# A change to a kernel

A Trainium2 kernel in Tile. Each change is traced through the code before it is run; then its result is given, and at the end why.

## The inputs

From the reference program:

~~~python
D_MODEL = 1024
BATCH = 1
SEQ = 256
DEPTH = 1
D_MIX = 512
N_BRANCH = 3
GLA_HEADS = 4
GLA_DK = 64
GLA_DV = 128
GLA_RANK = 16
GLA_TAU = 16.0
GLA_CHUNK = 64
POOL_WINDOWS = (2, 4, 8, 16)
POOL_GROUPS = 4
POOL_GC = D_MIX // POOL_GROUPS
MOBA_HEADS = 8
MOBA_DH = D_MIX // MOBA_HEADS
MOBA_BLOCK = 256
MOBA_TOPK = 3
MOBA_QBLOCK = 128
D_FF = -(-8 * D_MODEL // (3 * 256)) * 256
EPS = 1e-6
NEG = -1e30
IN_SIZES = (GLA_HEADS * GLA_DK, GLA_HEADS * GLA_DK, GLA_HEADS * GLA_DV, GLA_RANK,
            GLA_HEADS * GLA_DV, D_MIX, D_MIX, D_MIX, D_MIX, N_BRANCH * D_MODEL)
D_IN = sum(IN_SIZES)
D_FF_2 = 2816
HEAD_DIM = 64
NSA_HEADS = 8
NSA_KV_GROUPS = 2
NSA_HPG = NSA_HEADS // NSA_KV_GROUPS
CMP_BLOCK = 32
CMP_STRIDE = 16
CMP_HIDDEN = 256
SEL_BLOCK = 64
SEL_TOP_N = 16
SEL_Q_BLOCK = 64
WINDOW = 512
WIN_Q_BLOCK = 128
FOX_HEADS = 8
FOX_Q_BLOCK = 128
MEM_LEN = 256
MEM_HEADS = 4
MEM_HEAD_DIM = D_MODEL // MEM_HEADS
NUM_BUCKETS = 32
MAX_DISTANCE = 128
RMS_EPS = 1e-6
def setup_inputs(seed=0):
    out = dict(first_inputs(seed))
    for name, value in second_inputs(seed + 1).items():
        if name != "x":
            out[name + "_2"] = value
    return out
def setup_inputs(seed=0):
    import zlib
    import numpy as np
    out = dict(_drawn_inputs(seed))
    spreads = {}
    factors = {'gla_b_g': 2.933,
     'ffn1_norm_2': 8.0,
     'mix_norm_2': 8.0,
     'cmp_pos_k_2': 8.0,
     'cmp_pos_v_2': 3.42,
     'mem_q_norm_2': 8.0,
     'mem_kv_norm_2': 8.0,
     'ffn2_norm_2': 23.991,
     'final_norm_2': 8.378}
    for name, (base, spread) in spreads.items():
        noise = np.random.default_rng([zlib.crc32(name.encode()), seed]).standard_normal(out[name].shape)
        drawn = base * np.exp(spread * noise) if base else spread * noise
        out[name] = __import__('jax').numpy.asarray(drawn.astype(out[name].dtype))
    for name, factor in factors.items():
        out[name] = (out[name] * factor).astype(out[name].dtype)
    return out
~~~

## The kernel

This version passes the check below. Parts that the changes do not touch are left out, as marked.

~~~python
from contextlib import ExitStack
import numpy as np
import concourse.bacc as bacc
import concourse.bass as bass
import concourse.tile as tile
from concourse import mybir
from concourse.bass_utils import run_bass_kernel_spmd
F32 = mybir.dt.float32
F32R = mybir.dt.float32r
U32 = mybir.dt.uint32
AF = mybir.ActivationFunctionType
OP = mybir.AluOpType
AX = mybir.AxisListType
PSUM = bass.MemoryType.PSUM
T = 256
D = 1024
KD = D // 128
# ... lines 18 to 20 left out
WT = 2080
WB = 7
GLA_SLOTS = (128, 1, 2, 4, 8, 16, 32, 64, 129)
NCMP = 15
# ... lines 25 to 30 left out
def shape_constants():
# ... lines 32 to 62 left out
    cols = np.concatenate([np.arange(128), np.arange(256)])[None, :]
# ... lines 64 to 68 left out
    ohr = np.zeros((33, 384), f)
    dist = 255 - y
    ohr[t5_bucket(dist), y] = dist >= 0
    ohr[32] = np.where(dist < 0, NEG, 0)
    c["oh_tok"] = ohr
    xx = np.arange(512)
    dist = xx - 256
    ohb = np.zeros((33, 512), f)
    ohb[t5_bucket(dist), xx] = dist >= 0
    ohb[32] = np.where(dist < 0, NEG, 0)
    c["oh_cmp"] = ohb
    tt = (np.arange(2)[None, :, None] * 128 + p[:, None, None])
# ... lines 81 to 86 stand in the diff
    return c
def build(nc, tc, I, out, stop=None, taps=None):
    es = ExitStack()
    with es:
        _build(nc, tc, I, out, es, stop, taps or {})
def _build(nc, tc, I, out, es, stop, taps):
    P = lambda name, bufs=1, **kw: es.enter_context(tc.tile_pool(name=name, bufs=bufs, **kw))
    wp = P("w")
    cp = P("c")
    xp = P("x")
    hp = P("h")
    sm = P("s")
    pacc = P("pacc", space=PSUM)
    psc = P("psc", space=PSUM)
    dp = P("dram", space=bass.MemoryType.DRAM)
    mm = nc.tensor.matmul
    vec, act, pool = nc.vector, nc.scalar, nc.gpsimd
# ... lines 104 to 106 left out
    def dram2(x):
        return x[0] if len(x.shape) == 3 else x
    def bcast(x, n, off=0, parts=128):
        return bass.AP(tensor=x.tensor, offset=x.offset + off, ap=[[0, parts], [1, n]])
    ident = cp.tile([128, 128], F32, name="ident")
    half = cp.tile([128, 1], F32, name="half")
    one = cp.tile([128, 1], F32, name="one")
    vec.memset(half, -0.5)
# ... lines 115 to 132 stand in the diff
            m = na * b
            H = wp.tile([128, WT // 2], F32R, name="wh", tag="wh", bufs=WB)
            L = wp.tile([128, WT // 2], F32R, name="wl", tag="wl", bufs=WB)
            r = raw[:, a0 * b:a0 * b + m]
            views = [(H[:, :m], L[:, :m], r)]
            if pairs:
                hv, lv = [w[:, :m].rearrange("p (a j g d) -> p a j g d", a=na, j=4, g=2) for w in (H, L)]
                rv = r.rearrange("p (a g j d) -> p a g j d", a=na, g=2, j=4)
                views = [(hv[:, :, :, g], lv[:, :, :, g], rv[:, :, g]) for g in range(2)]
            for hv, lv, rv in views:
                act.activation(hv, rv, AF.Copy)
                vec.tensor_tensor(lv, rv, hv.bitcast(F32), op=OP.subtract)
            parts.append((a0, na, H[:, :m].rearrange("p (a b) -> p a b", a=na),
                          L[:, :m].rearrange("p (a b) -> p a b", a=na)))
        return parts
    def wsubs(w, c0, n, K=KD, pairs=False):
        w = dram2(w)
        ks = min(K, WT // n)
        if K % ks:
            ks = K // 2
        v = w.rearrange("(k p) n -> p k n", p=128)
        return [(k0 + a0, na, H, L) for k0 in range(0, K, ks)
                for a0, na, H, L in split(v[:, k0:k0 + ks, c0:c0 + n], ks, n, pairs)]
    def mm3(ps, lh, ll, rh, rl, first, last):
        mm(ps, lh, rh, start=first, stop=False)
        mm(ps, lh, rl, start=False, stop=False)
        mm(ps, ll, rh, start=False, stop=last)
    def acc(n=512):
        return pacc.tile([128, 512], F32, name="acc", tag="acc", bufs=4)
    def tok_half(subs, n, hT, t, off=0):
        ps = acc()
        hH, hL = hT
        tot = sum(s[1] for s in subs)
        ts = slice(t * 128, t * 128 + 128)
        for k0, ks, H, L in subs:
# ... lines 168 to 172 left out
    def tok(w, c0, n, hT, evac, K=KD, subs=None):
        subs = subs or wsubs(w, c0, n, K)
        for t in range(2):
            evac(t, tok_half(subs, n, hT, t))
        return subs
    def stat(subs, sel, hT):
        ps = acc()
        hH, hL = hT
        tot = sum(s[1] for s in subs)
        for k0, ks, H, L in subs:
            for k in range(ks):
                kk = k0 + k
                mm3(ps[:, :256], sel(H[:, k]), sel(L[:, k]), hH[:, kk, :], hL[:, kk, :], kk == 0, kk == tot - 1)
        return ps[:, :256]
    def cols(j):
        return lambda w: w[:, j * 128:j * 128 + 128]
# ... lines 189 to 192 left out
        pool.tensor_tensor(r2, r, half.to_broadcast([128, m]), op=OP.pow)
        return r2
    def hl_from(ps, H, L, scale=None):
        if scale is None:
            act.activation(H, ps, AF.Copy)
            vec.tensor_tensor(L, ps, H.bitcast(F32), op=OP.subtract)
        else:
            act.activation(H, ps, AF.Copy, scale=scale)
            vec.scalar_tensor_tensor(L, ps, scale, H.bitcast(F32), op0=OP.mult, op1=OP.subtract)
    def tp_bank():
        return psc.tile([128, 512], F32, name="tp", tag="tp", bufs=2)
    def transposed(src, t, H, L, k0=0, scale=None):
        n = src.shape[-1] // 128
# ... lines 206 to 215 stand in the diff
    def small_T(ap, n):
        return (ap.tile([128, 4, T], F32R, name="oH", tag="oT", bufs=n),
                ap.tile([128, 4, T], F32R, name="oL", tag="oT", bufs=n))
    def junk(shape, name):
        return sm.tile(shape, F32, name=name, tag="junk", bufs=3)
    def wide(name):
        return hp.tile([128, 2, D], F32, name=name, tag="h8", bufs=4)
    def norm_half(src, nw, t, hT):
        sq = junk([128, D], "sq")
        ss = sm.tile([128, 1], F32, name="ss", tag="ss", bufs=4)
        act.activation(sq, src, AF.Square, accum_out=ss)
        r = rstd_of(ss, D)
        y = junk([128, D], "y")
        vec.scalar_tensor_tensor(y, src, r, nw, op0=OP.mult, op1=OP.mult)
        transposed(y, t, hT[0], hT[1])
    def norm_hT(src, nw):
        hT = hT_tiles()
        for t in range(2):
            norm_half(src[:, t], nw, t, hT)
        return hT
    def post_norm(t, ps, nw):
        ss = sm.tile([128, 2], F32, name="ss2", tag="ss2", bufs=4)
        for c in range(2):
            jk = junk([128, 512], "jk")
            act.activation(jk, ps[c], AF.Square, accum_out=ss[:, c:c + 1])
        s1 = sm.tile([128, 1], F32, name="s1", tag="ss", bufs=4)
        vec.tensor_tensor(s1, ss[:, 0:1], ss[:, 1:2], op=OP.add)
        r = rstd_of(s1, D)
        y = junk([128, D], "py")
        for c in range(2):
            cs = slice(c * 512, c * 512 + 512)
            vec.scalar_tensor_tensor(y[:, cs], ps[c], r, nw[:, cs], op0=OP.mult, op1=OP.mult)
# ... lines 248 to 258 stand in the diff
                H = fp.tile([128, nk, T], F32R, name="pH%d" % c0)
                L = fp.tile([128, nk, T], F32R, name="pL%d" % c0)
                pT.append((H, L))
                sg = wsubs(wg, c0, n)
# ... lines 263 to 281 stand in the diff
            s0 = 0
            for gsz in groups:
                subs = [(2 * s + a0, na, H, L) for s in range(s0, s0 + gsz)
                        for a0, na, H, L in split(v[:, 2 * s:2 * s + 2, :], 2, D)]
                s0 += gsz
                for t in range(2):
                    ts = slice(t * 128, t * 128 + 128)
                    for c in range(2):
                        cs = slice(c * 512, c * 512 + 512)
                        for k0, ks, H, L in subs:
                            for k in range(ks):
                                kk = k0 + k
# ... lines 294 to 299 stand in the diff
        ps = [[None, None], [None, None]]
        subs = [wsubs(w, c * 512, 512) for c in range(2)]
        for c in range(2):
            for t in range(2):
                ps[t][c] = tok_half(subs[c], 512, hT, t)
        for t in range(2):
            post(t, ps[t])
    def add_half(scale):
        def post(t, ps):
            for c in range(2):
                cs = slice(c * 512, c * 512 + 512)
                vec.scalar_tensor_tensor(x[:, t, cs], ps[c], scale, x[:, t, cs], op0=OP.mult, op1=OP.add)
        return post
    def heads_attn(ap, q, k, v, bias, n=8):
        o = [acc(), acc()]
        sums = ap.tile([128, 2, 8], F32, name="sums", tag="sums", bufs=2)
        for h in range(n):
# ... lines 317 to 322 left out
            nm = ap.tile([128, 2], F32, name="nm", tag="nm", bufs=3)
# ... lines 324 to 327 left out
            tp = tp_bank()
# ... lines 329 to 338 left out
            mm(o[1][:, hs], pT[:, 256:384], v(1, h), start=False, stop=True)
        return o, sums
    def log_sigmoid(ap, z, n, tag):
        m = junk([128, 2, n], "lsm")
        vec.scalar_tensor_tensor(m, z, -1.0, z, op0=OP.mult, op1=OP.min)
        act.activation(m, m, AF.Exp)
        act.activation(m, m, AF.Ln, bias=one)
        vec.scalar_tensor_tensor(m, z, 0.0, m, op0=OP.min, op1=OP.subtract)
        return m
    def gated(ap, m, th, y, first):
        if first:
            vec.scalar_tensor_tensor(m, th, 1.0, y, op0=OP.add, op1=OP.mult)
        else:
            tmp = junk([128, 512], "gtmp")
            vec.scalar_tensor_tensor(tmp, th, 1.0, y, op0=OP.add, op1=OP.mult)
            pool.tensor_tensor(m, m, tmp, op=OP.add)
    def block1_mixer():
        hT = norm_hT(x, nw0)
        w_in = I["w_in"]
        with tc.tile_pool(name="b1", bufs=1) as ap, ExitStack() as gs:
            gp = gs.enter_context(tc.tile_pool(name="b1g", bufs=1))
            lev_f = wp.tile([128, WT], F32, name="levf", tag="raw", bufs=3)[:, :9 * 128]
            nc.gpsimd.dma_start(lev_f, I["levels"])
# ... lines 362 to 378 stand in the diff
            ps = stat(sub, cols(0), hT)
            vec.tensor_copy(g1[0:16], ps[0:16])
            z = junk([128, 2, 256], "z")
            for t in range(2):
                ps = psc.tile([128, 512], F32, name="lg", tag="tp", bufs=2)
                mm(ps[:, :256], g1[:, t * 128:t * 128 + 128], wg2, start=True, stop=True)
                act.activation(z[:, t], ps[:, :256], AF.Copy)
            g = log_sigmoid(gp, z, 256, "g")
            gH = gp.tile([128, 2, 256], F32R, name="gH")
            gL = gp.tile([128, 2, 256], F32R, name="gL")
            hl_from(g, gH, gL)
            gq = gp.tile([128, 2, T], F32, name="gq")
            gk = gp.tile([128, 2, T], F32, name="gk")
            sub = wsubs(w_in, 0, 512)
# ... lines 393 to 399 left out
            def ev(t, ps):
                act.activation(gv[:, t], ps, AF.Copy)
            tok(w_in, 512, 512, hT, ev)
            AT = gp.tile([128, 4, 3, 128], F32, name="AT")
            for j in range(2):
                f = wide("f").rearrange("p a (s t) -> p a s t", s=8)
                for t in range(2):
                    for c in range(2):
# ... lines 408 to 411 left out
                        act.activation(f[:, t, c * 4:c * 4 + 4].rearrange("p s t -> p (s t)"), ps, AF.Exp,
                                       scale=1.0 / 16.0)
# ... lines 414 to 419 left out
                for e in range(2):
                    h = 2 * j + e
                    rs = slice(e * 64, e * 64 + 64)
                    dg = psc.tile([128, 512], F32, name="dg", tag="sc", bufs=2)
                    for t in range(2):
                        ts = slice(t * 128, t * 128 + 128)
# ... lines 426 to 430 left out
                    for t in range(2):
                        lp = psc.tile([128, 512], F32, name="lp", tag="sc", bufs=2)
                        for i in range(7):
                            m = 1 << i
                            sl = i + (1 if t == 0 else 0)
                            up = f[rs, t, sl].rearrange("p (b u m) -> p b u m", u=2, m=m)[:, :, 1, :]
                            mm(lp[:, i * 64:i * 64 + 64], kf[rs, t, sl], up, start=True, stop=True)
# ... lines 438 to 442 left out
            sr = gp.tile([128, 2, 512], F32, name="sr")
            def ev(t, ps):
                th = junk([128, 512], "th")
                act.activation(th, ps, AF.Tanh, scale=0.5)
                vec.scalar_tensor_tensor(sr[:, t], th, 1.0, ps, op0=OP.add, op1=OP.mult)
# ... lines 448 to 454 stand in the diff
                    hs = slice(h * 128, h * 128 + 128)
                    if t == 0:
                        mm(o[:, hs], AT[:, h, 0], gv[:, 0, hs], start=True, stop=True)
                    else:
                        mm(o[:, hs], AT[:, h, 2], gv[:, 0, hs], start=True, stop=False)
                        mm(o[:, hs], AT[:, h, 1], gv[:, 1, hs], start=False, stop=True)
                sq = junk([128, 4, 128], "osq")
                act.activation(sq.rearrange("p h d -> p (h d)"), o, AF.Square)
                ss = gp.tile([128, 4], F32, name="gss", tag="gss", bufs=2)
                vec.tensor_reduce(ss, sq, axis=AX.X, op=OP.add)
                r = rstd_of(ss, 128, 4)
                ya = junk([128, 512], "ya")
                for h in range(4):
                    hs = slice(h * 128, h * 128 + 128)
                    vec.scalar_tensor_tensor(ya[:, hs], o[:, hs], r[:, h:h + 1], sr[:, t, hs], op0=OP.mult,
# ... lines 470 to 477 stand in the diff
            nc.gpsimd.dma_start(band, I["band"].rearrange("p (g n) -> p g n", g=4))
            nc.gpsimd.dma_start(pw, I["pool_w"][0].rearrange("g c d -> c g d"))
            psl = bp.tile([128, 4], F32, name="psl")
            with nc.allow_non_contiguous_dma("small vector"):
                nc.gpsimd.dma_start(psl, I["pool_scale"][0].rearrange("(g p) -> p g", p=128))
            u = junk([128, 2, 512], "u")
# ... lines 484 to 490 stand in the diff
                mm(ps[:, 0:256], u[:, 0, cs], band[:, g, 0:256], start=True, stop=False)
                mm(ps[:, 128:256], u[:, 1, cs], band[:, g, 256:384], start=False, stop=True)
                pg = junk([128, 256], "pg")
                vec.tensor_copy(pg, ps[:, 0:256])
                ps2 = psc.tile([128, 512], F32, name="pl2", tag="tp", bufs=2)
                mm(ps2[:, 0:256], pw[:, g], pg, start=True, stop=True)
                hl_from(ps2[:, 0:256], ob[0][:, g], ob[1][:, g], psl[:, g:g + 1])
            mq = bp.tile([128, 4, T], F32, name="mq")
            mk = bp.tile([128, 4, T], F32, name="mk")
            sub = wsubs(w_in, 2064, 512)
            for j in range(4):
                ps = stat(sub, cols(j), hT)
                act.activation(mq[:, j], ps, AF.Copy, scale=0.125)
            sub = wsubs(w_in, 2576, 512)
            for j in range(4):
                ps = stat(sub, cols(j), hT)
                vec.tensor_copy(mk[:, j], ps)
            mv = bp.tile([128, 2, 512], F32, name="mv")
            def ev(t, ps):
                act.activation(mv[:, t], ps, AF.Copy)
            tok(w_in, 3088, 512, hT, ev)
            def bias(h, s, sc):
                vec.scalar_tensor_tensor(s, dist, -(2.0 ** -(h + 1)), sc[:, :384], op0=OP.mult, op1=OP.add)
            rs = lambda h: slice((h % 2) * 64, (h % 2) * 64 + 64)
            o, sums = heads_attn(bp, lambda h: mq[rs(h), h // 2], lambda h: mk[rs(h), h // 2],
# ... lines 516 to 522 stand in the diff
                                  rc[:, t, :, None].to_broadcast([128, 8, 64]), op=OP.mult)
# ... lines 524 to 552 stand in the diff
            nc.gpsimd.dma_start(tb[0:32], I["rel_bias_table_2"])
            oht = junk([33, 384], "oht")
            nc.gpsimd.dma_start(oht, I["oh_tok"])
            ohc = junk([33, 512], "ohc")
            nc.gpsimd.dma_start(ohc, I["oh_cmp"])
            dr = dp.tile([8, 128, 384], F32, name="dr")
            db = dp.tile([8, 512], F32, name="db")
            for oh, n in ((oht, 384), (ohc, 512)):
                ps = tp_bank()
                mm(ps[0:8, :n], tb, oh, start=True, stop=True)
                rr = junk([8, 512], "rr")
                vec.tensor_copy(rr[:, :n], ps[0:8, :n])
                if n == 384:
# ... lines 566 to 572 stand in the diff
            for h in range(8):
                nc.gpsimd.dma_start(bT[h * 15:h * 15 + 15],
                                    bass.AP(tensor=db.tensor, offset=db.offset + h * 512 + 1,
                                            ap=[[16, NCMP], [1, 256]]))
# ... lines 577 to 579 left out
            for t in range(2):
                ps = tp_bank()
                mm(ps[:, 0:120], bT[:, t * 128:t * 128 + 128], flip, start=True, stop=True)
                vec.tensor_copy(bcm[:, t], ps[:, 0:120])
            cmask = bp.tile([128, 2, NCMP], F32, name="cmask")
            nc.gpsimd.dma_start(cmask, I["cmp_mask"].rearrange("p (t c) -> p t c", t=2))
            chead = bp.tile([120, 8], F32, name="chead")
            nc.gpsimd.dma_start(chead, I["cmp_head"])
            crep = bp.tile([NCMP, 120], F32, name="crep")
# ... lines 589 to 595 stand in the diff
                ps = stat(sub, cols(j), hT)
                pv = ps.rearrange("p (t r) -> p r t", r=2)
                vec.tensor_copy(kv2[0:64, 0], pv[0:64, 0])
                act.activation(tmp[0:64, 1], pv[0:64, 1], AF.Copy)
                act.activation(tmp[64:128, 0], pv[64:128, 0], AF.Copy)
                vec.tensor_copy(kv2[64:128, 1], pv[64:128, 1])
                nc.gpsimd.dma_start(kv2[64:128, 0], tmp[0:64, 1])
                nc.gpsimd.dma_start(kv2[0:64, 1], tmp[64:128, 0])
# ... lines 604 to 615 stand in the diff
            sub = wsubs(w, 0, 512, pairs=True)
            for j in range(4):
                ps = stat(sub, cols(j), hT)
                act.activation(qn[:, j], ps, AF.Copy, scale=0.125)
            sub = wsubs(w, 896, 408)
            kw_ = bp.tile([128, T], F32, name="kw_")
            vec.tensor_copy(kw_, stat(sub, cols(1), hT))
            vsw = bp.tile([128, 2, 384], F32, name="vsw")
            gth = bp.tile([128, 2, 24], F32, name="gth")
            def ev(t, ps):
                act.activation(vsw[:, t], ps[:, 0:384], AF.Copy)
                act.activation(gth[:, t], ps[:, 384:408], AF.Tanh, scale=0.5)
# ... lines 628 to 649 stand in the diff
                vec.tensor_tensor(h3, hx, hx, op=OP.mult)
                vec.tensor_scalar(h3, h3, 0.044715, 1.0, op0=OP.mult, op1=OP.add)
                vec.tensor_tensor(h3, h3, hx, op=OP.mult)
                act.activation(h3, h3, AF.Tanh, scale=float(np.sqrt(2.0 / np.pi)))
                vec.tensor_scalar(hx, hx, 0.5, None, op0=OP.mult)
                vec.scalar_tensor_tensor(hid.rearrange("p m g c -> p m (g c)"), h3, 1.0, hx, op0=OP.add, op1=OP.mult)
                ps = tp_bank()
                for g in range(2):
                    for m in range(2):
                        if nm == "k":
                            mm(ps[g * 64:g * 64 + 64, 0:NCMP], w2[:, m], hid[:, m, g], start=m == 0, stop=m == 1)
# ... lines 661 to 675 left out
            on = bp.tile([128, 2, 512], F32, name="on")
            h8 = lambda a: a.rearrange("p (h d) -> p h d", h=8)
            def combine(i, t, o, sums, first):
# ... lines 679 to 686 left out
                else:
                    tmp = junk([128, 512], "ctmp")
                    vec.tensor_tensor(h8(tmp), h8(o), fb, op=OP.mult)
                    pool.tensor_tensor(on[:, t], on[:, t], tmp, op=OP.add)
            for t in range(2):
                ts = slice(t * 128, t * 128 + 128)
# ... lines 693 to 709 left out
                tp = tp_bank()
# ... lines 711 to 717 left out
            def bias(h, s, sc):
                vec.tensor_tensor(s[:, 0:128], sc[:, 0:128], Tz[:, h, 128:256], op=OP.add)
                vec.tensor_tensor(s[:, 128:384], sc[:, 128:384], Tz[:, h], op=OP.add)
            for i, (kk, v0) in enumerate(((ks_, 0), (kw_, 256))):
                o, sums = heads_attn(bp, lambda h: qn[grow(h), h % 4], lambda h: kk[grow(h)],
                                     lambda s, h: vsw[:, s, v0 + (h // 4) * 64:v0 + (h // 4) * 64 + 64], bias)
                for t in range(2):
                    combine(1 + i, t, o[t], sums[:, t], False)
            oa = small_T(ap, 4)
# ... lines 727 to 732 stand in the diff
            nc.gpsimd.dma_start(tri, I["tri"])
            causal = bp.tile([128, 128], F32, name="causal")
            nc.gpsimd.dma_start(causal, I["causal"])
            bfg = bp.tile([128, 8], F32, name="bfg")
            nc.gpsimd.dma_start(bfg, bcast(I["mix_b_forget_2"], 8))
            qf = bp.tile([128, 4, T], F32, name="qf")
            kf = bp.tile([128, 4, T], F32, name="kf2")
            vf = bp.tile([128, 2, 512], F32, name="vf")
            fz = bp.tile([128, 2, 8], F32, name="fz")
            sub = wsubs(w, 2328 + 260, 260)
            def ev(t, ps):
                act.activation(vf[:, t, 260:512], ps[:, 0:252], AF.Copy)
                vec.tensor_tensor(fz[:, t], ps[:, 252:260], bfg, op=OP.add)
# ... lines 746 to 766 left out
            def ev(t, ps):
                act.activation(vf[:, t, 0:260], ps[:, 0:260], AF.Copy)
            tok(w, 2328, 260, hT, ev)
            sub = wsubs(w, 1304, 512)
            for j in range(4):
                act.activation(qf[:, j], stat(sub, cols(j), hT), AF.Copy, scale=0.125)
            sub = wsubs(w, 1816, 512)
            for j in range(4):
                vec.tensor_copy(kf[:, j], stat(sub, cols(j), hT))
            def bias(h, s, sc):
                vec.scalar_tensor_tensor(s[:, 0:128], sc[:, 0:128], ct[:, 0, h:h + 1], fb[:, h, 0:128], op0=OP.add,
                                         op1=OP.add)
                vec.scalar_tensor_tensor(s[:, 128:384], sc[:, 128:384], ct[:, 1, h:h + 1], fb[:, h, 128:384],
                                         op0=OP.add, op1=OP.add)
            rs = lambda h: slice((h % 2) * 64, (h % 2) * 64 + 64)
            o, sums = heads_attn(bp, lambda h: qf[rs(h), h // 2], lambda h: kf[rs(h), h // 2],
                                 lambda s, h: vf[:, s, h * 64:h * 64 + 64], bias)
            rc = bp.tile([128, 2, 8], F32, name="rc2")
            vec.reciprocal(rc, sums)
            ob = small_T(ap, 4)
            for t in range(2):
                ym = junk([128, 512], "ym")
# ... lines 789 to 802 stand in the diff
                    def ev(t, ps):
                        gated(bp, mixed[:, t, c * 512:c * 512 + 512], ths[b, c][:, t], ps, b == 0)
                    tok(I[wn], c * 512, 512, oT, ev, K=4)
            mT = hT_tiles()
# ... lines 807 to 827 stand in the diff
                sub = wsubs(I["mem_w_q_2"], c * 512, 512)
                for j in range(4):
                    act.activation(qT[:, c * 4 + j], stat(sub, cols(j), hT), AF.Copy, scale=1.0 / 16.0)
            oT = hT_tiles()
            for h in range(4):
                sc = psc.tile([128, 512], F32, name="msc", tag="sc", bufs=2)
                sums = ap.tile([128, 2], F32, name="msum", tag="msum", bufs=2)
                nm = ap.tile([128, 2], F32, name="mnm", tag="mnm", bufs=2)
                p = ap.tile([128, 2, 256], F32, name="mp", tag="mp", bufs=2)
                for t in range(2):
                    ts = slice(t * 128, t * 128 + 128)
# ... lines 839 to 847 left out
                tp = tp_bank()
# ... lines 849 to 862 left out
    def final():
        nw = norm_w(I["final_norm_2"])
        for t in range(2):
            sq = junk([128, D], "sq")
            ss = sm.tile([128, 1], F32, name="ss", tag="ss", bufs=4)
            act.activation(sq, x[:, t], AF.Square, accum_out=ss)
            r = rstd_of(ss, D)
            y = junk([128, D], "y")
            vec.scalar_tensor_tensor(y, x[:, t], r, nw, op0=OP.mult, op1=OP.mult)
            nc.sync.dma_start(out[0, t * 128:t * 128 + 128], y)
    def dump():
        nc.sync.dma_start(out[0].rearrange("(h p) d -> p h d", p=128), x)
    block1_mixer()
    if stop == "mix1":
# ... lines 877 to 886 stand in the diff
    if stop == "mix2":
        return dump()
# ... lines 889 to 895 stand in the diff
    "w_branch_b", "w_branch_c", "w_out", "norm_mix_post", "norm_ffn_pre", "ffn_w_gate", "ffn_w_up", "ffn_w_down",
    "norm_ffn_post", "mem_2", "rel_bias_table_2", "ffn1_norm_2", "ffn1_w_gate_2", "ffn1_w_up_2", "ffn1_w_down_2",
    "mix_norm_2", "mix_w_in_2", "mix_b_forget_2", "cmp_pos_k_2", "cmp_pos_v_2", "cmp_k_w1_2", "cmp_k_w2_2",
    "cmp_v_w1_2", "cmp_v_w2_2", "w_up_nsa_2", "w_up_fox_2", "mix_w_out_2", "mem_q_norm_2", "mem_kv_norm_2",
    "mem_w_q_2", "mem_w_kv_2", "mem_w_o_2", "ffn2_norm_2", "ffn2_w_gate_2", "ffn2_w_up_2", "ffn2_w_down_2",
    "final_norm_2",
]
def kernel(**inputs):
    nc = bacc.Bacc("TRN2", target_bir_lowering=False, num_devices=1)
    arrays = {n: np.ascontiguousarray(inputs[n]) for n in _INS}
    arrays.update(shape_constants())
    I = {n: nc.dram_tensor("in_" + n, a.shape, mybir.dt.from_np(a.dtype), kind="ExternalInput").ap()
# ... lines 908 to 913 left out
~~~

## The check

Each version is built for the chip and then run in the instruction-level simulator with its race detector on. The run must end, and the outputs must be finite and agree with the reference within bounds. A version can fail by a data race, a semaphore race, a deadlock, NaN or inf, wrong values, a read of memory that it has not written, or a refusal by the build. The simulator fills memory that was never written with NaN and refuses most reads of bytes that still belong to an earlier tile. Tile gives a tile its slot at its first write; tiles of one tag take their slots in the order in which the code first writes them, while other ready work may be reordered; a deadlock over slots is found when the kernel is built. The race detector takes semaphore waits and drains, with what follows from them, as order. Queue order serves between TensorE's matmuls and transposes, except in the row-tile case below; on another engine it does not order a compute instruction's write after an earlier compute instruction's read, whatever the distance. It also counts as data races, when nothing orders them, two engines on one PSUM bank and 32-partition quadrant, reads included; two matmuls from different row tiles of one tiling mode into one bank and quadrant; and two Pool instructions in which different Q7 cores both read or both write the same 16 partitions, the cores being counted from each operand's start partition. A wait on an engine's compute instruction covers its earlier compute instructions. Most reads of SBUF or PSUM bytes last written under another tensor's name are refused, padding included.

## Change 1, to the kernel above

~~~diff
--- before.py
+++ after.py
@@ -81,6 +81,8 @@
     c["cmp_mask"] = (tt >= np.arange(NCMP)[None, None, :] * 16 + 31).astype(f).reshape(128, 2 * NCMP)
     hc = np.arange(8 * NCMP)
     c["cmp_head"] = (hc[:, None] // NCMP == np.arange(8)[None, :]).astype(f)
+    blk = np.arange(128)
+    c["cmp_sum"] = ((blk[:, None] % 32 == np.arange(32)[None, :]) & (blk[:, None] % 32 < 30)).astype(f)
     c["cmp_flip"] = ((hc[:, None] // NCMP == hc[None, :] // NCMP)
                      & (hc[:, None] % NCMP == NCMP - 1 - hc[None, :] % NCMP)).astype(f)
     c["cmp_rep"] = (np.arange(NCMP)[:, None] == hc[None, :] % NCMP).astype(f)
@@ -115,18 +117,24 @@
     vec.memset(one, 1.0)
     x = xp.tile([128, 2, D], F32, name="x")
     xin = I["x"][0].rearrange("(h p) d -> p h d", p=128)
-    nc.scalar.dma_start(x[:, 0], xin[:, 0])
-    nc.gpsimd.dma_start(x[:, 1], xin[:, 1])
-    def norm_w(src):
+    for t in range(2):
+        nc.sync.dma_start(x[:, t], xin[:, t])
+    def norm_w(src, eng=nc.gpsimd):
         t = sm.tile([128, D], F32, name="nw", tag="nw", bufs=2)
-        nc.gpsimd.dma_start(t, bcast(src, D))
+        eng.dma_start(t, bcast(src, D))
         return t
-    nw0 = norm_w(I["norm_mix_pre"])
-    nc.gpsimd.dma_start(ident, I["ident"])
+    nw0 = norm_w(I["norm_mix_pre"], nc.scalar)
+    nc.scalar.dma_start(ident, I["ident"])
     def split(src, a, b, pairs=False):
         n = a * b
         raw = wp.tile([128, WT], F32, name="raw", tag="raw", bufs=3)
-        nc.sync.dma_start(raw[:, :n].rearrange("p (a b) -> p a b", a=a), src)
+        rv = raw[:, :n].rearrange("p (a b) -> p a b", a=a)
+        if isinstance(src, list):
+            w = b // len(src)
+            for i, one_src in enumerate(src):
+                nc.sync.dma_start(rv[:, :, i * w:i * w + w], one_src)
+        else:
+            nc.sync.dma_start(rv, src)
         parts = []
         na = a if n <= WT // 2 else a // 2
         for a0 in range(0, a, na):
@@ -206,10 +214,12 @@
         for g in range(0, n, 4):
             tp = tp_bank()
             for k in range(4):
-                nc.tensor.transpose(tp[:, k * 128:k * 128 + 128], src[:, (g + k) * 128:(g + k + 1) * 128], ident)
+                last = nc.tensor.transpose(tp[:, k * 128:k * 128 + 128], src[:, (g + k) * 128:(g + k + 1) * 128],
+                                           ident)
             ts = slice(t * 128, t * 128 + 128)
             hl_from(tp.rearrange("p (k t) -> p k t", k=4), H[:, k0 + g:k0 + g + 4, ts], L[:, k0 + g:k0 + g + 4, ts],
                     scale)
+        return last
     def hT_tiles(k=KD):
         return (hp.tile([128, k, T], F32R, name="hH", tag="h8", bufs=4),
                 hp.tile([128, k, T], F32R, name="hL", tag="h8", bufs=4))
@@ -248,11 +258,17 @@
         for c in range(2):
             cs = slice(c * 512, c * 512 + 512)
             vec.tensor_tensor(x[:, t, cs], x[:, t, cs], y[:, cs], op=OP.add)
-    def ffn(src, nw, wg, wu, wd, post, then):
+    def ffn(src, nw, wg, wu, wd, post, fill=None):
         hT = norm_hT(src, nw)
         KF = FF // 128
         with tc.tile_pool(name="ffn", bufs=1) as fp:
+            if fill:
+                fill(fp)
             pT = []
+            late = []
+            def flush():
+                while late:
+                    late.pop(0)()
             for c0 in range(0, FF, 512):
                 n = min(512, FF - c0)
                 nk = n // 128
@@ -263,19 +279,22 @@
                 gs = []
                 for t in range(2):
                     ps = tok_half(sg, n, hT, t)
+                    flush()
                     g = fp.tile([128, 512], F32, name="g", tag="g", bufs=4)
                     act.activation(g[:, :n], ps[:, :n], AF.Silu)
                     gs.append(g)
                 su = wsubs(wu, c0, n)
                 for t in range(2):
                     ps = tok_half(su, n, hT, t)
-                    g = gs[t]
-                    vec.tensor_tensor(g[:, :n], g[:, :n], ps[:, :n], op=OP.mult)
-                    tp = tp_bank()
-                    for k in range(nk):
-                        nc.tensor.transpose(tp[:, k * 128:k * 128 + 128], g[:, k * 128:k * 128 + 128], ident)
-                    ts = slice(t * 128, t * 128 + 128)
-                    hl_from(tp[:, :n].rearrange("p (k t) -> p k t", k=nk), H[:, :, ts], L[:, :, ts])
+                    flush()
+                    vec.tensor_tensor(gs[t][:, :n], gs[t][:, :n], ps[:, :n], op=OP.mult)
+                    def tail(g=gs[t], t=t, n=n, nk=nk, H=H, L=L):
+                        tp = tp_bank()
+                        for k in range(nk):
+                            nc.tensor.transpose(tp[:, k * 128:k * 128 + 128], g[:, k * 128:k * 128 + 128], ident)
+                        ts = slice(t * 128, t * 128 + 128)
+                        hl_from(tp[:, :n].rearrange("p (k t) -> p k t", k=nk), H[:, :, ts], L[:, :, ts])
+                    late.append(tail)
             v = dram2(wd).rearrange("(k p) n -> p k n", p=128)
             accs = [[acc(), acc()] for t in range(2)]
             groups = [1] * 7 + [2, 2]
@@ -294,6 +313,7 @@
                                 pH, pL = pT[kk // 4]
                                 mm3(accs[t][c], pH[:, kk % 4, ts], pL[:, kk % 4, ts], H[:, k, cs], L[:, k, cs],
                                     kk == 0, kk == KF - 1)
+                    flush()
             for t in range(2):
                 post(t, accs[t])
     def out_proj(w, hT, post):
@@ -362,17 +382,15 @@
             lev = gp.tile([128, 9 * 128], F32R, name="lev")
             lmask = gp.tile([128, 7, 64], F32, name="lmask")
             nc.gpsimd.dma_start(lmask, I["level_mask"].rearrange("p (l n) -> p l n", l=7))
-            wg2 = ap.tile([33, 256], F32, name="wg2")
+            wg2 = gp.tile([33, 256], F32, name="wg2")
             vec.memset(wg2, 0.0)
             nc.gpsimd.dma_start(wg2[0:16], I["gla_w_g2"][0])
             nc.gpsimd.dma_start(wg2[32:33], I["gla_b_g"])
-            g1 = ap.tile([33, T], F32, name="g1")
+            g1 = gp.tile([33, T], F32, name="g1")
             vec.memset(g1, 0.0)
             vec.memset(g1[32:33], 1.0)
-            gnw = ap.tile([128, 128], F32, name="gnw")
+            gnw = gp.tile([128, 128], F32, name="gnw")
             nc.gpsimd.dma_start(gnw, bcast(I["gla_norm"], 128))
-            dist = ap.tile([128, 384], F32, name="dist")
-            nc.gpsimd.dma_start(dist, I["dist"])
             act.activation(lev, lev_f, AF.Copy)
             pool.tensor_scalar(gnw, gnw, 0.5, None, op0=OP.mult)
             sub = wsubs(w_in, 1024, 128)
@@ -448,7 +466,7 @@
                 srv = sr[:, t].rearrange("p (h d) -> p h d", h=4)
                 pool.tensor_tensor(srv, srv, gnw[:, None, :].to_broadcast([128, 4, 128]), op=OP.mult)
             tok(w_in, 1040, 512, hT, ev)
-            oa = small_T(ap, 6)
+            oa = small_T(ap, 2)
             for t in range(2):
                 o = acc()
                 for h in range(4):
@@ -470,8 +488,19 @@
                                              op1=OP.mult)
                 transposed(ya, t, oa[0], oa[1])
                 tap("gla%d" % t, ya)
+            ths = {}
+            def gates(bs, c):
+                for b in bs:
+                    th = ap.tile([128, 2, 512], F32, name="gth%d%d" % (b, c), tag="gth", bufs=4)
+                    ths[b, c] = th
+                    def ev(t, ps):
+                        act.activation(th[:, t], ps, AF.Tanh, scale=0.5)
+                    tok(w_in, 3600 + b * D + c * 512, 512, hT, ev)
+            gates([1, 0, 2], 0)
             gs.close()
             bp = gs.enter_context(tc.tile_pool(name="b1m", bufs=1))
+            dist = bp.tile([128, 384], F32, name="dist")
+            nc.gpsimd.dma_start(dist, I["dist"])
             braw = wp.tile([128, WT], F32, name="band", tag="raw", bufs=3)
             band = braw[:, :1536].rearrange("p (g n) -> p g n", g=4)
             pw = braw[:, 1536:2048].rearrange("p (g n) -> p g n", g=4)
@@ -484,7 +513,7 @@
             def ev(t, ps):
                 act.activation(u[:, t], ps, AF.Copy)
             tok(w_in, 1552, 512, hT, ev)
-            ob = small_T(ap, 6)
+            ob = small_T(bp, 4)
             for g in range(4):
                 cs = slice(g * 128, g * 128 + 128)
                 ps = psc.tile([128, 512], F32, name="pl", tag="tp", bufs=2)
@@ -516,7 +545,7 @@
                                  lambda s, h: mv[:, s, h * 64:h * 64 + 64], bias)
             rc = bp.tile([128, 2, 8], F32, name="rc")
             vec.reciprocal(rc, sums)
-            oc = small_T(ap, 6)
+            oc = small_T(bp, 4)
             for t in range(2):
                 ym = junk([128, 512], "ym")
                 vec.tensor_tensor(ym.rearrange("p (h d) -> p h d", h=8), o[t].rearrange("p (h d) -> p h d", h=8),
@@ -524,29 +553,27 @@
                 transposed(ym, t, oc[0], oc[1])
                 tap("moba%d" % t, ym)
             mixed = wide("mixed")
+            gates([0, 1, 2], 1)
             for c in range(2):
-                ths = {}
-                for b in range(3):
-                    th = bp.tile([128, 2, 512], F32, name="gth%d%d" % (b, c), tag="gth", bufs=4)
-                    ths[b] = th
+                for b, wn, oT in ((1, "w_branch_b", ob), (0, "w_branch_a", oa), (2, "w_branch_c", oc)):
+                    th = ths[b, c]
                     def ev(t, ps):
-                        act.activation(th[:, t], ps, AF.Tanh, scale=0.5)
-                    tok(w_in, 3600 + b * D + c * 512, 512, hT, ev)
-                for b, (wn, oT) in enumerate((("w_branch_b", ob), ("w_branch_a", oa), ("w_branch_c", oc))):
-                    gi = (1, 0, 2)[b]
-                    def ev(t, ps):
-                        gated(bp, mixed[:, t, c * 512:c * 512 + 512], ths[gi][:, t], ps, b == 0)
+                        gated(bp, mixed[:, t, c * 512:c * 512 + 512], th[:, t], ps, b == 1)
                     tok(I[wn], c * 512, 512, oT, ev, K=4)
             mT = hT_tiles()
             for t in range(2):
-                transposed(mixed[:, t], t, mT[0], mT[1], scale=0.5)
+                last = transposed(mixed[:, t], t, mT[0], mT[1], scale=0.5)
                 tap("mixed%d" % t, mixed[:, t])
+            with tc.issue_after(last.ins):
+                mem_norm()
             nw = norm_w(I["norm_mix_post"])
             out_proj(I["w_out"], mT, lambda t, ps: post_norm(t, ps, nw))
     def block2_mixer():
         hT = norm_hT(x, norm_w(I["mix_norm_2"]))
         w = I["mix_w_in_2"]
         with tc.tile_pool(name="b2", bufs=1) as ap, ExitStack() as gs:
+            with tc.tile_pool(name="b2v", bufs=1) as vp:
+                mem_v(vp)
             bp = gs.enter_context(tc.tile_pool(name="b2n", bufs=1))
             tb = bp.tile([33, 8], F32, name="tb")
             vec.memset(tb, 1.0)
@@ -566,7 +593,7 @@
                     nc.gpsimd.dma_start(dr, rr[:, None, :n].to_broadcast([8, 128, n]))
                 else:
                     nc.gpsimd.dma_start(db, rr)
-            Tz = bp.tile([128, 8, 256], F32, name="Tz")
+            Tz = wide("Tz").rearrange("p a (b n) -> p (a b) n", n=256)
             nc.gpsimd.dma_start(Tz, bass.AP(tensor=dr.tensor, offset=dr.offset + 127,
                                             ap=[[383, 128], [128 * 384, 8], [1, 256]]))
             bT = junk([120, 256], "bT")
@@ -589,7 +616,11 @@
             nc.gpsimd.dma_start(crep, I["cmp_rep"])
             kvs = {}
             sub = wsubs(w, 512, 384)
-            xq = {}
+            sel = bp.tile([128, 32], F32, name="sel")
+            nc.gpsimd.dma_start(sel, I["cmp_sum"])
+            X = hp.tile([128, 16, 128], F32R, name="X", tag="h8", bufs=4)
+            act.activation(X.rearrange("p i (a n) -> p i a n", n=32)[:, :, :, 30:32],
+                           sel[:, 0:1, None, None].to_broadcast([128, 16, 4, 2]), AF.Copy, scale=0.0)
             for j, nm in enumerate(("k", "v")):
                 kv2 = bp.tile([128, 2, 128], F32, name="kv2" + nm)
                 tmp = junk([128, 2, 128], "kvt" + nm)
@@ -604,12 +635,15 @@
                 pos = bp.tile([128, 16], F32, name="pos" + nm)
                 with nc.allow_non_contiguous_dma("small table"):
                     nc.gpsimd.dma_start(pos, I["cmp_pos_%s_2" % nm][0].rearrange("(i r) d -> (r d) i", r=2))
-                xk = bp.tile([128, 16, 2, NCMP], F32, name="xk" + nm)
+                xk = bp.tile([128, 16, 2, NCMP], F32, name="xk", tag="xk", bufs=1)
                 for g in range(2):
                     src = bass.AP(tensor=kv2.tensor, offset=kv2[:, g].offset,
                                   ap=[list(kv2.ap[0]), [1, 16], [8, NCMP]])
                     vec.tensor_tensor(xk[:, :, g], src, pos[:, :, None].to_broadcast([128, 16, NCMP]), op=OP.add)
-                xq[nm] = xk
+                e0 = 64 if nm == "v" else 0
+                xkf = xk.rearrange("p i g c -> p i (g c)")
+                act.activation(X[:, :, e0:e0 + 30], xkf, AF.Copy)
+                vec.tensor_tensor(X[:, :, e0 + 32:e0 + 62], xkf, X[:, :, e0:e0 + 30].bitcast(F32), op=OP.subtract)
             ks_ = bp.tile([128, T], F32, name="ks_")
             vec.tensor_copy(ks_, stat(sub, cols(2), hT))
             qn = bp.tile([128, 4, T], F32, name="qn")
@@ -628,22 +662,25 @@
             tok(w, 896, 408, hT, ev, subs=sub)
             kc = bp.tile([128, NCMP], F32, name="kc")
             vc = bp.tile([NCMP, 128], F32, name="vc")
-            for nm in ("k", "v"):
+            w1 = [dram2(I["cmp_%s_w1_2" % nm]).rearrange("(i p) n -> p i n", p=128) for nm in ("k", "v")]
+            hps = acc()
+            for i0 in range(0, 16, 4):
+                for k0, ks, H, L in split([w[:, i0:i0 + 4] for w in w1], 4, 512):
+                    for k in range(ks):
+                        i = i0 + k0 + k
+                        mm(hps, X[:, i], H[:, k], start=i == 0, stop=False)
+                        mm(hps, X[:, i], L[:, k], start=False, stop=i == 15)
+            hsb = junk([128, 512], "hsb")
+            act.activation(hsb, hps, AF.Copy)
+            for n, nm in enumerate(("k", "v")):
                 hid = bp.tile([128, 2, 2, NCMP], F32, name="hid", tag="hid", bufs=2)
-                w1 = dram2(I["cmp_%s_w1_2" % nm]).rearrange("(i p) n -> p i n", p=128)
-                raws = []
-                for i0 in (0, 8):
-                    raw = wp.tile([128, WT], F32, name="raw1", tag="raw", bufs=3)
-                    rv = raw[:, :2048].rearrange("p (a b) -> p a b", a=8)
-                    nc.sync.dma_start(rv, w1[:, i0:i0 + 8])
-                    raws.append(rv)
                 w2 = bp.tile([128, 2, 64], F32, name="w2", tag="w2", bufs=2)
                 nc.gpsimd.dma_start(w2, dram2(I["cmp_%s_w2_2" % nm]).rearrange("(k p) n -> p k n", p=128))
                 ps = tp_bank()
+                rs = slice(n * 64, n * 64 + 64)
                 for m in range(2):
-                    for i in range(16):
-                        mm(ps[:, m * 32:m * 32 + 30], raws[i // 8][:, i % 8, m * 128:m * 128 + 128],
-                           xq[nm][:, i].rearrange("p g c -> p (g c)"), start=i == 0, stop=i == 15)
+                    c0 = n * 256 + m * 128
+                    mm(ps[:, m * 32:m * 32 + 32], hsb[rs, c0:c0 + 128], sel[rs], start=True, stop=True)
                 hx = bp.tile([128, 2, 30], F32, name="hx", tag="hx", bufs=2)
                 vec.tensor_copy(hx, ps[:, 0:64].rearrange("p (m n) -> p m n", m=2)[:, :, 0:30])
                 h3 = bp.tile([128, 2, 30], F32, name="h3", tag="hx3", bufs=2)
@@ -727,6 +764,14 @@
             for t in range(2):
                 transposed(on[:, t], t, oa[0], oa[1])
                 tap("nsa%d" % t, on[:, t])
+            ths = {}
+            for b in range(2):
+                for c in range(2):
+                    th = ap.tile([128, 2, 512], F32, name="g2th%d%d" % (b, c), tag="gth", bufs=4)
+                    ths[b, c] = th
+                    def ev(t, ps):
+                        act.activation(th[:, t], ps, AF.Tanh, scale=0.5)
+                    tok(w, 2848 + b * D + c * 512, 512, hT, ev)
             gs.close()
             bp = gs.enter_context(tc.tile_pool(name="b2f", bufs=1))
             tri = bp.tile([128, 256], F32, name="tri")
@@ -789,14 +834,6 @@
                 vec.tensor_tensor(h8(ym), h8(o[t]), rc[:, t, :, None].to_broadcast([128, 8, 64]), op=OP.mult)
                 transposed(ym, t, ob[0], ob[1])
                 tap("fox%d" % t, ym)
-            ths = {}
-            for b in range(2):
-                for c in range(2):
-                    th = bp.tile([128, 2, 512], F32, name="g2th%d%d" % (b, c), tag="gth", bufs=4)
-                    ths[b, c] = th
-                    def ev(t, ps):
-                        act.activation(th[:, t], ps, AF.Tanh, scale=0.5)
-                    tok(w, 2848 + b * D + c * 512, 512, hT, ev)
             mixed = wide("mixed")
             for b, (wn, oT) in enumerate((("w_up_nsa_2", oa), ("w_up_fox_2", ob))):
                 for c in range(2):
@@ -807,21 +844,37 @@
             for t in range(2):
                 transposed(mixed[:, t], t, mT[0], mT[1], scale=0.5)
             out_proj(I["mix_w_out_2"], mT, add_half(1.0))
+    mkv = dp.tile([128, 2, 8, T], F32, name="mkv")
+    mnT = []
+    def mem_norm():
+        nw = norm_w(I["mem_kv_norm_2"])
+        mnT.extend(hT_tiles())
+        for t in range(2):
+            mt = junk([128, D], "memx")
+            nc.gpsimd.dma_start(mt, I["mem_2"][0, t * 128:t * 128 + 128])
+            norm_half(mt, nw, t, mnT)
+    def mem_k(c):
+        def fill(fp):
+            for u in range(2):
+                sub = wsubs(I["mem_w_kv_2"], c * 512 + u * 256, 256)
+                for j in range(2):
+                    sp = fp.tile([128, T], F32, name="sp", tag="sp", bufs=2)
+                    act.activation(sp, stat(sub, cols(j), mnT), AF.Copy)
+                    nc.gpsimd.dma_start(mkv[:, 0, c * 4 + u * 2 + j], sp)
+        return fill
+    def mem_v(fp):
+        for u in range(4):
+            def ev(t, ps):
+                sp = fp.tile([128, T], F32, name="sp", tag="sp", bufs=2)
+                act.activation(sp, ps[:, :T], AF.Copy)
+                nc.gpsimd.dma_start(mkv[:, 1, t * 4 + u], sp)
+            tok(I["mem_w_kv_2"], D + u * 256, 256, mnT, ev)
     def mem_attn():
         with tc.tile_pool(name="mem", bufs=1) as ap:
-            mt = ap.tile([128, 2, D], F32, name="memx")
-            nc.gpsimd.dma_start(mt, I["mem_2"][0].rearrange("(h p) d -> p h d", p=128))
-            mnT = norm_hT(mt, norm_w(I["mem_kv_norm_2"]))
-            kT = ap.tile([128, 8, T], F32, name="mkT")
-            for c in range(2):
-                sub = wsubs(I["mem_w_kv_2"], c * 512, 512)
-                for j in range(4):
-                    act.activation(kT[:, c * 4 + j], stat(sub, cols(j), mnT), AF.Copy)
-            v = ap.tile([128, 2, D], F32, name="mv2")
-            for c in range(2):
-                def ev(t, ps):
-                    act.activation(v[:, t, c * 512:c * 512 + 512], ps, AF.Copy)
-                tok(I["mem_w_kv_2"], D + c * 512, 512, mnT, ev)
+            kv = ap.tile([128, 2, 8, T], F32, name="mkvs")
+            nc.gpsimd.dma_start(kv, mkv)
+            kT = kv[:, 0]
+            v = kv[:, 1].rearrange("p (t k) d -> p t (k d)", t=2)
             hT = norm_hT(x, norm_w(I["mem_q_norm_2"]))
             qT = ap.tile([128, 8, T], F32, name="mqT")
             for c in range(2):
@@ -877,10 +930,10 @@
         return dump()
     nwp = norm_w(I["norm_ffn_post"])
     ffn(x, norm_w(I["norm_ffn_pre"]), I["ffn_w_gate"], I["ffn_w_up"], I["ffn_w_down"],
-        lambda t, ps: post_norm(t, ps, nwp), None)
+        lambda t, ps: post_norm(t, ps, nwp), mem_k(0))
     if stop == "ffn":
         return dump()
-    ffn(x, norm_w(I["ffn1_norm_2"]), I["ffn1_w_gate_2"], I["ffn1_w_up_2"], I["ffn1_w_down_2"], add_half(0.5), None)
+    ffn(x, norm_w(I["ffn1_norm_2"]), I["ffn1_w_gate_2"], I["ffn1_w_up_2"], I["ffn1_w_down_2"], add_half(0.5), mem_k(1))
     if stop == "ffn1":
         return dump()
     block2_mixer()
@@ -889,7 +942,7 @@
     mem_attn()
     if stop == "mem":
         return dump()
-    ffn(x, norm_w(I["ffn2_norm_2"]), I["ffn2_w_gate_2"], I["ffn2_w_up_2"], I["ffn2_w_down_2"], add_half(0.5), None)
+    ffn(x, norm_w(I["ffn2_norm_2"]), I["ffn2_w_gate_2"], I["ffn2_w_up_2"], I["ffn2_w_down_2"], add_half(0.5))
     final()
 _INS = [
     "x", "norm_mix_pre", "w_in", "gla_w_g2", "gla_b_g", "gla_norm", "pool_w", "pool_scale", "w_branch_a",
~~~

### Trace

1. Hunks in order.
- `cmp_sum`: new [128,32] constant.
- `x` loads move to `nc.sync`; `nw0` and `ident` move to `nc.scalar`; `split` takes a list of sources into tag `raw`.
- `transposed` returns `last`.
- `ffn`: `fill`, `late`, `flush`; the transposes of `g` into `H`, `L` are deferred; tags `acc`, `tp`, `g`.
- A `flush()` inside the down projection.
- `wg2`, `g1`, `gnw` move to `gp`; `dist` moves to `bp`.
- `oa` gets 2 slots in `ap`; `ob`, `oc` get 4 slots in `bp`.
- `gates`: tag `gth` in `ap`, `bufs=4`, six tiles.
- `mem_norm()` under `issue_after`; tags `h8`, `nw`, `junk`.
- `mem_v` at the head of block 2; `Tz` and `X` join tag `h8`.
- The compression matmul is rebuilt through `X`, `hps`, `hsb`, `sel`.
- Block 2 gates move earlier, into `ap`.
- DRAM tile `mkv`; `mem_k`, `mem_v`; `mem_attn` loads `kv`.

2. Loads. The `x`, `nw0` and `ident` loads are fp32 to fp32 with no cast, so SP and ACT may issue them. The list form of `split` writes `rv[:, :, 0:256]` and `rv[:, :, 256:512]` with `a=4`, n = 2048 ≤ `WT` = 2080. Both 4×256 pieces are filled, and `na = 2` gives m = 1024 ≤ 1040.

3. Tag `gth` in block 1, six tiles on four slots. First writes come in this order: (1,0), (0,0), (2,0), (0,1), (1,1), (2,1). The fifth and sixth need (1,0) and (0,0) released, and their readers are the `c = 0` branch loop, traced later. Does that close a cycle through `acc`? Tiles (1,1) and (2,1) hold 2 + 2 = 4 `acc` slots, and the branch matmuls `tok(I[wn], ...)` are later `acc` tiles. A slot is given at first write in code order, so all four are taken by accumulators whose `Tanh` cannot write. The `c = 0` branch for `b = 1` needs a fifth `acc` tile. The slots of (0,1) are released, because its `th` has the fourth slot; they go to (1,1) or (2,1). So the four slots end with (1,1) t=0,1 and (2,1) t=0,1. Those wait on `gth`, `gth` waits on `gated(... th[:, t] ...)` for (1,0), and that waits on an `acc` tile behind them. `o` of `heads_attn` is read before, by `ym`, so it frees its two slots but adds none beyond four. The passing code made three gates per `c` with four slots, then consumed them. This is a cycle: `acc` → `gth` → `acc`.

4. Recount of step 3 against the lines. `gates([1, 0, 2], 0)` makes 3 tiles; `gates([0, 1, 2], 1)` makes 3 more before `for c in range(2):`. All use `tag="gth", bufs=4` in `ap`. Each `tok` runs `for t in range(2): evac(t, tok_half(...))`, one `acc()` per `t`, with `bufs=4`. Blocked accumulators: 2 tiles × 2 = 4 = all slots. No reader of any `ths` entry exists before the branch loop. The count stands, and such a slot deadlock is found at build.

5. `ffn` deferral, with FF = 2816: chunks c0 = 0 … 2560, the last with n = 256, nk = 2.
- Trip c0 = 0: the flushes at gate t=0,1 and up t=0 are empty. Up t=0 appends tail 0; up t=1 flushes it and appends tail 1.
- Trip c0 = 512: gate t=0 flushes tail 1 of c0 = 0. In code order at most two `g` tiles are live against `bufs=4`.
- Trip c0 = 2560: tail 1 is still queued when the chunk loop ends.

6. Is that last tail traced before its reader? `groups = [1] * 7 + [2, 2]` sums to 11 = KF/2 with KF = 22. The new `flush()` has 20 spaces, the level of `for c in range(2)` inside `for t`. It runs after group 0, t = 0, which reads kk = 0, 1 from `pT[0]`. `pT[5]` is read at kk = 20, 21 in the last group, long after. The tail uses `tp`, not `acc`, so the four held `accs` do not block it. The default arguments bind `g, t, n, nk, H, L`, so each tail keeps its own tiles.

7. Tag `h8`, `bufs=4`, block 1. `mixed`, `mT` ×2 and `mnT` ×2 make five tiles. `mixed` is last read by the transposes that end in `last`, and `hT` by the gates. `mnT` therefore takes the slot of `mixed` and one former `hT` slot. `issue_after` points at an earlier TensorE instruction, which makes no cycle.

8. `h8` across the FFNs. `mnT` ×2 stays live until `mem_v`. Each `ffn` adds `hT` ×2, total 4. The new `hT` needs `mT` released by `out_proj`, or the previous `hT` released by the up matmuls, and both come earlier. In block 2, `hT` ×2 plus `mnT` ×2 fill the tag; `mem_v` is traced before `Tz` and `X`, needs only `acc`, weights and `sp`, and frees two slots for them. `mixed` follows after the NSA part ends.

9. `X`, shape [128,16,128]. Columns 30:32, 62:64, 94:96, 126:128 get `scale=0.0` times finite `sel`. k fills 0:30 and 32:62, v fills 64:94 and 96:126, so all 128 columns are written. `hps` is [128,512], one bank, `start` at i = 0 only. `sel[rs]` picks rows with `blk % 32 == col` below 30, adding the high and low rows. For v, rows 64:128 and columns 256 + m·128 match. `hsb[rs]` and `sel[rs]` share start partition 64. k and v use different row tiles but separate `tp_bank()` tiles. The list comprehension over `w` has its own scope, so `w` still names `mix_w_in_2`.

10. `mkv`. `mem_k(0)` writes `[:, 0, 0..3]`, `mem_k(1)` writes 4..7. `mem_v` writes `[:, 1, t*4+u]` for 0..7. The view `p (t k) d -> p t (k d)` restores column u·256 + d. All 16 slices are written before `dma_start(kv, mkv)`. `mem_norm` is defined before `block1_mixer()` is called.

11. Block 2 gates: four tiles on four slots, read in the final loop, with no fifth tile. `oa` in `ap` has two tiles on two slots; `ob`, `oc` four on four. SBUF totals cannot be formed because pool lines are left out; `gth` now adds 16 KiB to `ap` beside `gp` while `oT` drops by 16 KiB.

12. Weighing. The data paths in steps 5 to 10 close. The `gth`/`acc` cycle of steps 3 and 4 holds on every schedule, since first writes within a tag follow code order: four gate accumulators occupy all `acc` slots before the first branch matmul can start. It is met at build, ahead of any simulated fault. A space refusal is possible but unshown. The forecast is a deadlock.

Verdict before the run: it deadlocks (chance of passing: 10 in 100).

### Result

The version deadlocked.

~~~text
DeadlockException: Deadlock detected!
Tile nw_2296 (needed by I-2297, InstDMACopy from kernel.py::124) is waiting for a slot of tag 'nw' (without tag= or offset=, a tile's tag is its name) of pool 's' (bufs=2); all of that tag's slots are held by nw_2066, nw_2120.
Tile gth11_1646 (needed by I-1692, InstActivation from kernel.py::497) is waiting for a slot of tag 'gth' of pool 'b1' (bufs=4); all of that tag's slots are held by gth00_804, gth01_1573, gth10_731, gth20_877.
Tile acc_1802 (needed by I-1803, InstMatmult from kernel.py::165) is waiting for a slot of tag 'acc' (without tag= or offset=, a tile's tag is its name) of pool 'pacc' (bufs=4); all of that tag's slots are held by acc_1667, acc_1693, acc_1740, acc_1766.
Tile wh_1920 (needed by I-1922, InstActivation from kernel.py::151) is waiting for a slot of tag 'wh' (without tag= or offset=, a tile's tag is its name) of pool 'w' (bufs=7); all of that tag's slots are held by wh_1794, wh_1798, wh_1832, wh_1836, wh_1874, wh_1878, wh_1916.
Tile raw_2122 (needed by I-2123, InstDMACopy from kernel.py::137) is waiting for a slot of tag 'raw' (without tag= or offset=, a tile's tag is its name) of pool 'w' (bufs=3); all of that tag's slots are held by raw_1914, raw_1952, raw_1994.
If the tiles on a line above must be live at the same time, raise bufs= for their tag or give some of them another tag.
  line 963, in kernel: with tile.TileContext(nc) as tc:
~~~

## Trying a fix

Steps 3 and 4 found it: `gth11_1646` waits on four held `gth` slots, and `acc_1802` waits on the four accumulators of gates (1,1) and (2,1). Those two gates must follow the `c = 0` branch readers; (0,1) fits the fourth slot and stays early.

~~~diff
--- before.py
+++ after.py
@@ -554,6 +554,8 @@
                 tap("moba%d" % t, ym)
             mixed = wide("mixed")
-            gates([0, 1, 2], 1)
+            gates([0], 1)
             for c in range(2):
+                if c:
+                    gates([1, 2], 1)
                 for b, wn, oT in ((1, "w_branch_b", ob), (0, "w_branch_a", oa), (2, "w_branch_c", oc)):
                     th = ths[b, c]
~~~

Gates (1,1) and (2,1) now reuse slots whose readers, and whose readers' accumulators, come earlier in code order, so the cycle opens. The `nw`, `wh` and `raw` waits stood behind it. `hT` lives no longer than the end of the gates, before `mnT` needs a slot. The remaining risks are SBUF totals in block 2, where `gth` adds 16 KiB and `Tz` gives back 8 KiB, and a fault in the rebuilt compression that the deadlock hid. A pass is likelier than not. Chance of passing: 77 in 100.

The patched version passed the check.

The pass bears out the count and shows that the SBUF totals and the rebuilt compression hold; the patched version was not run on a chip. The patch cures the fault. It gives up tracing gates (1,1) and (2,1) ahead of all `c = 0` branches. "Those two gates must follow the `c = 0` branch readers" is too wide. By the count, gate (1,1) alone could stand ahead of the first reader, since it would hold two of the four `acc` slots and leave two for that branch; gate (2,1) would then have to follow only the branch that reads (1,0). That order was not run.

## Why change 1 failed

The check's rule decides it: tiles of one tag are first written in code order, so the accumulators of gates (1,1) and (2,1) took all four `acc` slots before the first branch could take one. Their `Tanh` had no `gth` slot to write, and only the branches, by reading the earlier gates, could free one. Before the change, each `c` made three gates on four slots and its branches read them before the next three were made.

On a chip. The build stops while the instructions are being ordered, so no program exists and nothing reaches a chip.

The trace in hindsight. Steps 3 and 4 decided it, and the message confirms their count. They rested partly on the left-out lines of `tok_half` and `heads_attn`. Step 11 left the SBUF totals open; the patched version alters no tile shape or `bufs` and was not refused for space. The lines judged in steps 5 to 10, the single `issue_after(last.ins)` among them, are kept in the patched version and passed with it, though no run tested them one by one. No second fault lay behind the deadlock.

To carry over. When producers of a tagged tile are hoisted above their readers, count the tiles of that tag written before the first reader against `bufs`. Then count the `acc` slots held by the blocked producers against those the first reader needs.
